# A change to a kernel

A Trainium2 kernel in Tile. Each change is traced through the code before it is run; then its result is given, and at the end why.

## The inputs

From the reference program:

~~~python
D_MODEL = 1024
BATCH = 1
SEQ = 256
DEPTH = 1
CTX_LEN = 256
GRID_W = 64
EPS = 1e-6
ATT_HEADS = 8
ATT_KV_HEADS = 2
ATT_GROUP = ATT_HEADS // ATT_KV_HEADS
HEAD_DIM = 128
ROPE_PAIRS_PER_AXIS = HEAD_DIM // 4
ROPE_THETA = 10000.0
Q_BLOCK = 128
GLA_HEADS = 4
GLA_DK = 64
GLA_DV = 128
GLA_RANK = 16
GLA_TAU = 16.0
GLA_CHUNK = 64
HY_WIDTH = 512
HY_ORDER = 2
HY_BANDS = 16
HY_EMB = 1 + 2 * HY_BANDS
HY_FFN = 64
HY_DECAY_SLOW = -math.log(1e-2) / 1.5
HY_DECAY_FAST = -math.log(1e-2) / 0.3
N_EXPERTS = 16
N_GROUPS = 4
EXPERTS_PER_GROUP = N_EXPERTS // N_GROUPS
TOP_K = 2
D_EXPERT = 512
N_BRANCH = 3
ATT_Q_W = ATT_HEADS * HEAD_DIM
ATT_KV_W = ATT_KV_HEADS * HEAD_DIM
GLA_K_W = GLA_HEADS * GLA_DK
GLA_V_W = GLA_HEADS * GLA_DV
KV_SPLITS = (ATT_KV_W, ATT_KV_W, GLA_K_W, GLA_V_W, 2 * GLA_RANK)
REST_SPLITS = (ATT_Q_W, GLA_K_W, GLA_V_W, 3 * HY_WIDTH, N_BRANCH * D_MODEL)
N_KV_COLS = sum(KV_SPLITS)
N_IN = N_KV_COLS + sum(REST_SPLITS)
DEPTH_2 = 2
PLE_DIM = 256
def setup_inputs(seed=0):
    out = dict(first_inputs(seed))
    for name, value in second_inputs(seed + 1).items():
        if name != "x":
            out[name + "_2"] = value
    return out
def setup_inputs(seed=0):
    import zlib
    import numpy as np
    out = dict(_drawn_inputs(seed))
    spreads = {}
    factors = {'q_norm_g': 8.0,
     'k_norm_g': 8.0,
     'gla_ba': 8.0,
     'gla_norm_g': 5.134,
     'hy_conv_b': 4.454,
     'hy_pos_b1': 8.0,
     'hy_sin_freq': 8.0,
     'hy_pos_b2': 5.719,
     'hy_decay': 2.85,
     'ab_q_norm_2': 8.0,
     'ab_kv_norm_2': 8.0,
     'c_subln_2': 8.0,
     'ffn_conv_b_2': 8.0}
    for name, (base, spread) in spreads.items():
        noise = np.random.default_rng([zlib.crc32(name.encode()), seed]).standard_normal(out[name].shape)
        drawn = base * np.exp(spread * noise) if base else spread * noise
        out[name] = jnp.asarray(drawn.astype(out[name].dtype))
    for name, factor in factors.items():
        out[name] = (out[name] * factor).astype(out[name].dtype)
    return out
~~~

## The kernel

This version passes the check below. Parts that the changes do not touch are left out, as marked.

~~~python
import math
from contextlib import ExitStack
import numpy as np
import concourse.bass as bass
import concourse.tile as tile
from concourse import mybir
F32 = mybir.dt.float32
F32R = mybir.dt.float32r
I32 = mybir.dt.int32
AF = mybir.ActivationFunctionType
OP = mybir.AluOpType
AX = mybir.AxisListType.X
PSUM = bass.MemoryType.PSUM
N = 256
D = 1024
CAP = 64
N_EXP = 16
ALPHA = 4 ** 0.25
LAMBDA_INIT = 0.8 - 0.6 * math.exp(-0.3)
FF = 2816
CGROUPS = {
    "base": "ident ones pick up ones16 slots prio invf_a invf_b",
# ... lines 23 to 29 left out
def shape_constants():
# ... lines 31 to 33 left out
    same = (s // 64) == (t // 64)
# ... lines 35 to 44 left out
    one["pick"] = np.tile(s % 32 == 0, (1, 128))
# ... lines 46 to 49 left out
    one["slots"] = np.tile(np.arange(64)[None, :] / 16, (128, 2))
    one["prio"] = np.tile((16 - np.arange(16))[None, :], (128, 1))
# ... lines 52 to 79 left out
    for nm, rot in (("invf_a", 16), ("invf_b", 32)):
        e = np.arange(0, rot, 2, dtype=f32) / f32(rot)
        one[nm] = np.tile((f32(1) / (f32(500000.0) ** e).astype(f32)).astype(f32)[None, :], (128, 1))
# ... lines 83 to 88 left out
    cols, groups, at, n = {}, {}, [], 0
# ... lines 90 to 99 left out
CCOLS, CSPAN, CDATA, CMASK = shape_constants()
def pack(w, kt, cols):
    k, m = w.shape
    v = w.reshape(k // (128 * kt), kt, 128, m // cols, cols)
    return np.ascontiguousarray(v.transpose(3, 0, 2, 1, 4)).reshape(-1, 128, kt * cols)
def feat(v):
    return np.ascontiguousarray(v.reshape(-1, 128).T)
def lay_out(I):
# ... lines 108 to 140 left out
    for i in range(2):
# ... lines 142 to 146 left out
        out[f"p{i}"] = np.ascontiguousarray(I["p_2"][i, 0].T)
    par = {
        "c": np.stack([feat(I["c"][0]), feat(I["c_ctx"])], 2).reshape(128, 16),
        "b_mod1": feat(I["b_mod"][0, :2048]),
        "norm1_g": feat(I["norm1_g"][0]),
        "conv_w": np.stack([feat(I["hy_conv_w"][0, j]) for j in range(3)], 1).reshape(128, 36),
        "conv_b": feat(I["hy_conv_b"][0]),
        "subln": feat(I["c_subln_2"][0]),
        "router_w": I["router_w"].reshape(8, 128, 16).transpose(1, 0, 2).reshape(128, 128),
    }
    for i in range(2):
        par[f"fconv_w{i}"] = np.stack([feat(I["ffn_conv_w_2"][i, j]) for j in range(3)], 1).reshape(128, 66)
        par[f"fconv_b{i}"] = feat(I["ffn_conv_b_2"][i])
        for k in ("ln_mix", "ln_ffn"):
            par[f"{k}_g{i}"] = feat(I[f"{k}_g_2"][i])
            par[f"{k}_b{i}"] = feat(I[f"{k}_b_2"][i])
    out["par"] = np.ascontiguousarray(np.concatenate([par[k] for k, _ in PAR], 1))
    out["pos_w1"], out["pos_w2"], out["pos_w3"] = I["hy_pos_w1"][0], I["hy_pos_w2"][0], I["hy_pos_w3"][0]
    out["pos_v"] = np.ascontiguousarray(np.stack([I["hy_pos_b1"][0], I["hy_pos_b2"][0], I["hy_sin_freq"][0]], 1))
    out["decay"] = I["hy_decay"].reshape(1, 2048)
    out["skip"] = I["hy_skip"].reshape(1, 1024)
    out["wa2"], out["ba"] = I["gla_wa2"][0].reshape(32, 256), I["gla_ba"].reshape(1, 512)
    out["b_mod2"] = I["b_mod"][:, 2048:]
    og = np.concatenate([np.arange(1, 128, 2), np.arange(0, 128, 2)])
    kg, qg = I["k_norm_g"][0], I["q_norm_g"][0]
    out["row_a"] = np.concatenate([kg[eo], kg[og], qg[eo], qg[og]])[None]
    out["gla_g"] = I["gla_norm_g"]
    out["row_b"] = np.concatenate([I["router_b"], I["ab_q_norm_2"][0], I["ab_kv_norm_2"][0]])[None]
    out["lam"] = I["c_lambda_2"].reshape(1, 256)
    out["norm2_g"] = I["norm2_g"]
    out["pos"] = I["positions_2"].reshape(2, 128).T
    for i in range(2):
        for k in ("ln_mix", "ln_ffn"):
            out[f"{k}_gb{i}"] = np.ascontiguousarray(np.concatenate([I[f"{k}_g_2"][i], I[f"{k}_b_2"][i]]))[None]
    return {k: np.ascontiguousarray(v) for k, v in out.items()}
PAR = [("c", 16), ("b_mod1", 16), ("norm1_g", 8), ("conv_w", 36), ("conv_b", 12), ("router_w", 128), ("subln", 1)]
for _i in range(2):
    PAR += [(f"fconv_w{_i}", 66), (f"fconv_b{_i}", 22)]
    for _k in ("ln_mix", "ln_ffn"):
        PAR += [(f"{_k}_g{_i}", 8), (f"{_k}_b{_i}", 8)]
ROW_A = [("kg", 128), ("kgs", 128), ("qg", 128), ("qgs", 128)]
ROW_B = [("router_b", 16), ("ab_q_g", 384), ("ab_kv_g", 256)]
def offsets(spec):
    out, n = {}, 0
    for k, w in spec:
        out[k] = slice(n, n + w)
        n += w
    return out, n
PCOLS, NPAR = offsets(PAR)
ROWS = {"row_a": offsets(ROW_A), "row_b": offsets(ROW_B)}
def stream_order():
    o = []
    def add(name, lo, hi, kt, cols, cut="k"):
        for i in range(lo, hi):
            o.append((name, i, kt, cols, cut))
    add("mod1", 0, 8, 1, 2048, None)
    add("w_kv", 0, 2, 4, 512)
    add("w_aq", 0, 4, 4, 512)
    add("w_gkq", 0, 2, 4, 512)
    add("w_gv", 0, 2, 4, 512)
    add("w_ga", 0, 1, 8, 32, "")
    m2 = 0
    for b in range(3):
        for j in range(4):
            add("w_brg", 4 * (2 - b) + j, 4 * (2 - b) + j + 1, 8, 256, "c")
            if b:
                add("mod2", m2, m2 + 1, 1, 2048, None)
                m2 += 1
            if b == 1 and j == 1:
                add("w_gog", 0, 2, 4, 512)
        if b == 0:
            add("w_br_att", 0, 4, 8, 256, "c")
            add("w_hyu", 0, 6, 8, 256, "c")
        else:
            for j in range(2):
                add("w_br_gla" if b == 1 else "w_br_hy", j, j + 1, 4, 512, "c")
                add("mod2", m2, m2 + 2, 1, 2048, None)
                m2 += 2
    add("w_out", 0, 4, 2, 1024, "c")
    for e in range(N_EXP + 1):
        if e < N_EXP:
            add("moe_gu", 4 * e, 4 * e + 4, 2, 1024, None)
        if e:
            add("moe_down", 2 * e - 2, 2 * e, 2, 1024, None)
    add("ab_c", 0, 4, 4, 336)
    add("ab_a", 0, 6, 4, 512)
    add("ab_q", 0, 2, 3, 384, "3")
    add("ab_kv", 0, 1, 2, 1024)
    add("ab_out", 0, 4, 2, 1024, "c")
    for i in range(2):
        if i:
            for n in range(4):
                add("c_qk", 2 * n, 2 * n + 2, 4, 512)
                add("c_v", n, n + 1, 8, 256)
            add("c_out", 0, 4, 2, 1024, "c")
        add(f"ple_proj{i}", 0, 1, 2, 1024)
        for j in range(11):
            add(f"ffn_gate{i}", j, j + 1, 8, 256, "c")
            add(f"ffn_up{i}", j, j + 1, 8, 256, "c")
            if j in range(1, 10):
                add(f"ffn_down{i}", j - 1, j, 2, 1024)
        add(f"ffn_down{i}", 9, 11, 2, 1024)
        add(f"ple_gate{i}", 0, 4, 4, 512)
    return o
BUFS = {"u8": 19, "u4": 8, "u2": 6, "u1": 3, "uh": 4, "us": 7}
RAW = {None: 3, "mod1": 8, "moe_gu": 9, "moe_down": 9}
PIECES = {"k": 2, "c": 2, "3": 3, "": 1}
AHEAD = {None: 3}
NEAR = 4
class Clocked:
    now = {"P": 0.0, "S": 0.0, "V": 0.0}
    there, last = {}, 0.0
    def __init__(self, engine, kind):
        self.engine, self.kind = engine, kind
    def __getattr__(self, name):
# ... lines 262 to 287 left out
    def __init__(self):
        self.jobs = []
    def add(self, gen):
        self.jobs.append([gen, max(Clocked.now["S"], Clocked.now["V"]) + 0.15])
        return gen
    def step(self):
        job = self.jobs[0]
        Clocked.last = 0.0
        if next(job[0], self) is self:
            self.jobs.pop(0)
        job[1] = Clocked.last + 0.15
    def tick(self):
        if self.jobs and Clocked.now["P"] >= self.jobs[0][1]:
            self.step()
    def finish(self, g):
        while any(j[0] is g for j in self.jobs):
            self.step()
def program(ctx, tc, A, out, dump=None):
# ... lines 306 to 308 left out
    sb = ctx.enter_context(tc.tile_pool(name="sb", bufs=1))
    pp = ctx.enter_context(tc.tile_pool(name="pp", bufs=8, space=PSUM))
    V, S, G, P = nc.vector, nc.scalar, nc.gpsimd, nc.tensor
    V, S, P = Clocked(V, "V"), Clocked(S, "S"), Clocked(P, "P")
# ... lines 313 to 315 left out
    def T(shape, name, dt=F32, tag=None):
        n = 4
        for s in shape[1:]:
            n *= s
        if tag is None:
            for t, lim in (("us", 128), ("uh", 512), ("u1", 1024), ("u2", 2048), ("u4", 4096), ("u8", 8192)):
                if n <= lim:
                    tag = t
                    break
        uid[0] += 1
        t = sb.tile(list(shape), dt, tag=tag, bufs=BUFS.get(tag, 1), name=f"{name}{uid[0]}")
        return t
    def T2(shape, name):
        n = 4 * math.prod(shape[1:])
        if n > 4096:
            return T(shape, name + "H", F32R), T(shape, name + "L", F32R)
        t = T([shape[0], 2, *shape[1:]], name, F32R)
        return t[:, 0], t[:, 1]
    def PS(name="ps"):
        uid[0] += 1
        t = pp.tile([128, 512], F32, tag="ps", bufs=8, name=f"{name}{uid[0]}")
        return t
    def mm3(ps, aH, aL, bH, bL, start, stop):
        P.matmul(ps, aH, bH, start=start, stop=False)
        P.matmul(ps, aH, bL, start=False, stop=False)
        P.matmul(ps, aL, bH, start=False, stop=stop)
    def split(h, l, src):
        S.activation(h, src, AF.Copy)
        V.tensor_tensor(l, src, h, op=OP.subtract)
    def bcast(ap, cols):
        return bass.AP(tensor=ap.tensor, offset=ap.offset, ap=[[0, 128], [1, cols]])
    def rsqrt(v, n, tag="us"):
        y = T([128, n], "rs", tag=tag)
        a = T([128, n], "rsa", tag=tag)
        V.tensor_scalar(y.bitcast(I32), v.bitcast(I32), -0.5, 1597463007.0, op0=OP.mult, op1=OP.add)
        for _ in range(3):
            V.tensor_tensor(a, y, y, op=OP.mult)
            V.scalar_tensor_tensor(a, a, -0.5, v, op0=OP.mult, op1=OP.mult)
            V.scalar_tensor_tensor(y, a, 1.5, y, op0=OP.add, op1=OP.mult)
        return y
    order = stream_order()
    pieces = [(i, u) for i, o in enumerate(order) for u in range(PIECES.get(o[4], 1))]
    raws, halves = {}, {}
    pos = {"raw": 0, "split": 0, "take": 0}
    def load(depth=None):
        at = order[pieces[min(pos["take"], len(pieces) - 1)][0]][0]
        while pos["raw"] < len(order) and len(raws) < (depth or RAW.get(at, RAW[None])):
            i = pos["raw"]
            name, b, kt, cols, _ = order[i]
            t = T([128, kt, cols], "raw", tag="u8")
            nc.sync.dma_start(t.rearrange("p k c -> p (k c)"), A[name][b])
            raws[i] = t
            pos["raw"] += 1
    def stream():
        load()
        here = pieces[pos["take"]][0]
        while pos["split"] < len(pieces) and len(halves) <= AHEAD.get(order[here][0], AHEAD[None]):
            i, u = pieces[pos["split"]]
            if i > here + NEAR:
# ... lines 375 to 391 left out
    def take(name, b, u=0):
        i, v = pieces[pos["take"]]
        assert order[i][:2] == (name, b) and u == v, (order[i], v, name, b, u)
        stream()
        pos["take"] += 1
        return halves.pop((i, u)) if order[i][4] is not None else raws.pop(i)
    side = Side()
    def lin_tok(name, first, nk, xs, mts, cols, evac, sub=None, cut=2, hold=0, ready=None):
        ps = {m: PS() for m in mts}
        at, n, kept = 0, nk * cut, []
        def go(m, w, at, last):
            c = sub.get(m, cols) if sub else cols
            kt = w[0].shape[1]
            for k in range(kt):
                h, l = xs(at + k, m)
                mm3(ps[m][:, :c], h, l, w[0][:, k, :c], w[1][:, k, :c], at + k == 0, last and k == kt - 1)
            if last:
                evac(m, ps[m])
            side.tick()
        for i in range(n):
            w = take(name, first + i // cut, i % cut)
            if i == 0 and ready:
                ready(mts[0])
            for m in mts[:1] if i < hold else mts:
                go(m, w, at, i == n - 1)
            if i < hold:
                kept.append((w, at))
            at += w[0].shape[1]
            if i == min(hold, n) - 1:
                for m in mts[1:]:
                    if ready:
                        ready(m)
                    for w, a in kept:
                        go(m, w, a, i == n - 1 and a == kept[-1][1])
                kept = []
    def lin_feat(wh, wl, j, x, ps):
        kt = wh.shape[1]
        c = slice(j * 128, j * 128 + 128)
        for k in range(kt):
            h, l = x(k)
            mm3(ps, wh[:, k, c], wl[:, k, c], h, l, k == 0, k == kt - 1)
    def feat_block(name, b, x, per=1):
        for u in range(2):
            wh, wl = take(name, b, u)
            for j in range(per):
                g = u * per + j
                if g % 2 == 0:
                    ps = PS()
                lin_feat(wh, wl, j, x, ps[:, (g % 2) * 256:(g % 2) * 256 + 256])
                side.tick()
                if g % 2:
                    yield ps
    cg = {}
    def load_consts(g, eng):
        sp = CSPAN[g]
        t = T([128, sp.stop - sp.start], "c_" + g, tag="c_base" if g == "base" else None)
        eng.dma_start(t, A["cdata"][:, sp])
        cg[g] = t
    def C(name):
        g, sl = CCOLS[name]
        return cg[g][:, sl]
    par = T([128, NPAR], "par", tag="par")
# ... lines 454 to 463 left out
    def load_row(name):
        cols, n = ROWS[name]
        t = T([128, n], name)
        S.dma_start(t, bcast(A[name], n))
        for k, c in cols.items():
            rows[k] = t[:, c]
    load_row("row_a")
    stream()
    ident = C("ident")
    def Pc(k):
        return par[:, PCOLS[k]]
    def Rc(k):
        return rows[k]
    st = {}
    def sin_of(dst, src, n, parts):
        k = T([parts, n], "sk")
        r = src
        magic = 12582912.0
        V.tensor_scalar(k, src, 1 / (2 * math.pi), magic, op0=OP.mult, op1=OP.add)
        V.tensor_scalar(k, k, magic, None, op0=OP.subtract)
        for part in turns():
            V.scalar_tensor_tensor(r, k, -part, r, op0=OP.mult, op1=OP.add)
        lim = 3.1415925
        V.tensor_scalar(r, r, lim, -lim, op0=OP.min, op1=OP.max)
        S.activation(dst, r, AF.Sin)
    def hy_filters():
# ... lines 490 to 552 left out
        E_, O_ = [], []
# ... lines 554 to 568 left out
        for w, src, base in ((0, E_, 0), (1, O_, 256)):
# ... lines 570 to 585 left out
    def mod_rows(w, k, ps):
        for j in range(4):
            P.matmul(ps[32 * j:32 * j + 32], cs[:, k], w[:, 0, j * 512:j * 512 + 512], start=k == 0, stop=k == 7)
    xnT = []
    for src in xc:
# ... lines 591 to 635 left out
    def xs_lat_ctx(k, m):
        h, l = hs[m // 2]
        c = slice((m % 2) * 128, (m % 2) * 128 + 128)
        return h[:, k, c], l[:, k, c]
    def by_k(pair):
        return lambda k: (pair[0][:, k], pair[1][:, k])
    def xs_of(pair):
        def f(k, m):
            c = slice(m * 128, m * 128 + 128)
            return pair[0][:, k, c], pair[1][:, k, c]
        return f
# ... lines 647 to 653 left out
    def attention():
        cos2, sin2 = (C(k).rearrange("p (m d) -> p m d", m=2) for k in ("cos2", "sin2"))
        tabs = {}
        for w in "kq":
# ... lines 658 to 660 left out
            tabs[w] = (a, b)
        def rms(src, nh):
            sq = T([128, nh, 128], "sq")
            V.tensor_tensor(sq, src, src, op=OP.mult)
            v = T([128, nh], "v")
            V.tensor_reduce(v, sq, axis=AX, op=OP.add)
            V.tensor_scalar(v, v, 1 / 128, 1e-6, op0=OP.mult, op1=OP.add)
            return rsqrt(v, nh)
        def rope(dst, src, w, m, nh):
            a, b = tabs[w]
            t = T([128, nh, 128], "rt")
            s4 = src.rearrange("p h (t d) -> p h t d", t=2)
            for h2 in range(2):
                V.tensor_tensor(t.rearrange("p h (t d) -> p h t d", t=2)[:, :, h2], s4[:, :, 1 - h2],
                                b[:, m, h2 * 64:h2 * 64 + 64].unsqueeze(1).to_broadcast([128, nh, 64]), op=OP.mult)
            V.tensor_tensor(dst, src, a[:, m].unsqueeze(1).to_broadcast([128, nh, 128]), op=OP.mult)
            V.tensor_tensor(dst, dst, t, op=OP.add)
# ... lines 678 to 715 left out
        def scores(h):
            qH, qL = qT[h // 2]
            for m in range(2):
                banks[h, m] = ps = PS()
                c = slice(m * 128, m * 128 + 128)
                mm3(ps, qH[:, h % 2, c], qL[:, h % 2, c], kTH[:, h // 4], kTL[:, h // 4], True, True)
        def soft(h):
            nb = []
            for m in range(2):
                nb.append(T([128, 1], "nb"))
                V.tensor_reduce(nb[m], banks[h, m], axis=AX, op=OP.max)
                V.tensor_scalar(nb[m], nb[m], rq[m][:, h:h + 1], -1.0, op0=OP.mult, op1=OP.mult)
            for m in range(2):
                e, sm = T([128, 512], "e"), T([128, 1], "sm")
                S.activation(e, banks.pop((h, m)), AF.Exp, bias=nb[m], scale=rq[m][:, h:h + 1], accum_out=sm)
                probs[h, m] = e, sm
        def norm(h):
            for m in range(2):
                e, sm = probs[h, m]
                V.reciprocal(sm, sm)
                V.tensor_scalar(e, e, sm, None, op0=OP.mult)
        def turn(h):
            pt = pts[h] = T([128, 4, 2, 128], "pT")
            for m in range(2):
                ps = PS()
                e, _ = probs.pop((h, m))
                for k in range(4):
                    P.transpose(ps[:, k * 128:k * 128 + 128], e[:, k * 128:k * 128 + 128], ident)
                S.activation(pt[:, :, m], ps.rearrange("p (k t) -> p k t", k=4), AF.Copy)
        def weigh(h):
            ps = PS()
            pt = pts.pop(h).rearrange("p k m t -> p k (m t)")
            g = slice(256 + (h // 4) * 128, 384 + (h // 4) * 128)
            for k in range(4):
                P.matmul(ps[:, :256], kv[:, k, g], pt[:, k], start=k == 0, stop=k == 3)
            if h % 2 == 0:
                pair = T2([128, 2, 256], "ya")
                ya.extend((pair[0][:, a], pair[1][:, a]) for a in range(2))
            split(*ya[h], ps[:, :256])
# ... lines 755 to 771 left out
    def ev_gkq(m, ps):
        if m < 2:
            S.activation(gkq[:, m], ps, AF.Copy)
        else:
            S.activation(cgk[:, m - 2], ps[:, :256], AF.Copy)
# ... lines 777 to 846 left out
        def add_o(h, rows, i, p, lhs, rhs, stop):
            P.matmul(po[h][rows, (2 * i + p) * 128:(2 * i + p) * 128 + 128], lhs, rhs, start=first[h], stop=stop)
            first[h] = False
# ... lines 850 to 945 left out
    def gate_cols():
        gog = T([128, 2, 512], "gog")
        lin_tok("w_gog", 0, 2, xs_of(hs[0]), range(2), 512, lambda m, ps: S.activation(gog[:, m], ps, AF.Copy))
        st["gog"] = gog
# ... lines 950 to 962 left out
    def hyena():
# ... lines 964 to 983 left out
        for o in range(2):
            YH, YL = T2([128, 4, 512], "Y")
# ... lines 986 to 1061 left out
    for b, br in ((2, "att"), (1, "gla"), (0, "hy")):
# ... lines 1063 to 1078 left out
        if br == "hy":
            mH, mL = T2([128, 8, 256], "m")
        per = 2 if br == "att" else 4
        for i in range(8 // per):
            for j, ps in enumerate(feat_block("w_br_" + br, i, ys, per // 2)):
                c = slice(per * i + 2 * j, per * i + 2 * j + 2)
                p2 = ps.rearrange("p (a t) -> p a t", a=2)
# ... lines 1086 to 1099 left out
    def lin_sq(name, xs, evac, before=()):
        ps = {(m, n): PS() for m in range(2) for n in range(2)}
        kept = []
        def go(m, n, q, w):
            for k in range(2):
                h, l = xs(2 * q + k, m)
                mm3(ps[m, n], h, l, w[0][:, k], w[1][:, k], q + k == 0, q + k == 4)
            side.tick()
        for q in range(4):
            if q in before:
                before[q]()
            for n in range(2):
                w = (n, q, take(name, q, n))
                go(0, *w)
                if q > 1:
                    kept.append(w)
                else:
                    go(1, *w)
        evac(0, [ps[0, n] for n in range(2)])
        for w in kept:
            go(1, *w)
        evac(1, [ps[1, n] for n in range(2)])
    load_row("row_b")
    g2n = T([128, D], "g2n")
    S.dma_start(g2n, bcast(A["norm2_g"], D))
    V.scalar_tensor_tensor(scale2, scale2, 1.0, g2n, op0=OP.add, op1=OP.mult)
    x1 = T([128, 2, D], "x1")
# ... lines 1127 to 1131 left out
    def ev_out(m, ps):
# ... lines 1133 to 1139 left out
        V.tensor_scalar(ss, ss, 1 / D, 1e-6, op0=OP.mult, op1=OP.add)
        r = rsqrt(ss, 1)
        h = T([128, D], "h2")
        V.scalar_tensor_tensor(h, x1[:, m], r, scale2, op0=OP.mult, op1=OP.mult)
        V.tensor_tensor(h, h, shift2, op=OP.add)
# ... lines 1145 to 1152 left out
        for k4 in range(2):
# ... lines 1154 to 1160 left out
    def R(shape, name):
        return T(shape, name, tag="us")
# ... lines 1163 to 1166 left out
    V.tensor_scalar(sc, sc, 0.5, 0.5, op0=OP.mult, op1=OP.add)
# ... lines 1168 to 1170 left out
    pr = T([128, 8, 6], "pair")
# ... lines 1172 to 1175 left out
    V.tensor_reduce(gs, pr, axis=AX, op=OP.max)
    def first_max(v, n, prio):
        shape = [128, 2, n]
        mx = R([128, 2], "fm")
        V.tensor_reduce(mx, v, axis=AX, op=OP.max)
        p = R(shape, "fp")
        V.tensor_tensor(p, v, mx.unsqueeze(2).to_broadcast(shape), op=OP.is_equal)
        V.tensor_tensor(p, p, prio.unsqueeze(1).to_broadcast(shape), op=OP.mult)
        V.tensor_reduce(mx, p, axis=AX, op=OP.max)
        V.tensor_tensor(p, p, mx.unsqueeze(2).to_broadcast(shape), op=OP.is_equal)
        return p
# ... lines 1187 to 1190 left out
    V.tensor_tensor(sel, sel, ing, op=OP.mult)
    V.tensor_scalar(ing, ing, big, -big, op0=OP.mult, op1=OP.add)
    V.tensor_tensor(sel, sel, ing, op=OP.add)
# ... lines 1194 to 1197 left out
    V.tensor_tensor(mask, oh1, oh2, op=OP.add)
    V.tensor_tensor(gates, mask, sc, op=OP.mult)
    den = R([128, 2], "den")
    V.tensor_reduce(den, gates, axis=AX, op=OP.add)
    V.reciprocal(den, den)
    V.tensor_tensor(gates, gates, den.unsqueeze(2).to_broadcast(E3), op=OP.mult)
# ... lines 1204 to 1226 left out
            def fetch(k, i):
                t = fw[turn[0] % 3]
                turn[0] += 1
                nc.sync.dma_start(t.rearrange("p k c -> p (k c)"), A["moe_" + k][i])
                return t
# ... lines 1232 to 1256 left out
    V.tensor_scalar(keep, most, float(CAP), None, op0=OP.is_le)
    V.tensor_scalar(gates, gates, keep, None, op0=OP.mult)
# ... lines 1259 to 1266 left out
    def gather(e):
# ... lines 1268 to 1270 left out
                V.tensor_scalar(dp[:, m, a].rearrange("p d s -> p (d s)"), C("slots"), rank[:, m, e + a:e + a + 1],
                                mask[:, m, e + a:e + a + 1], op0=OP.is_equal, op1=OP.mult)
# ... lines 1273 to 1296 left out
        for a in range(2):
            grouped[e + a] = (xg[:, :, a], back[:, a], gsl[:, a:a + 1])
    posi = T([128, 2], "posi", I32)
    S.dma_start(posi, A["pos"])
    posf = T([128, 2], "posf")
    V.tensor_copy(posf, posi)
    rot = {}
    for w, n in (("a", 8), ("b", 16)):
# ... lines 1305 to 1310 left out
        V.tensor_scalar(k, af, 1 / (2 * math.pi), magic, op0=OP.mult, op1=OP.add)
        V.tensor_scalar(k, k, magic, None, op0=OP.subtract)
        for part in turns():
            V.scalar_tensor_tensor(af, k, -part, af, op0=OP.mult, op1=OP.add)
        V.tensor_scalar(af, af, 3.1415925, -3.1415925, op0=OP.min, op1=OP.max)
        c2, s2 = T([128, 2, 2, n], "c2", tag="uh"), T([128, 2, 2, n], "s2", tag="uh")
        S.activation(s2[:, :, 1], ang, AF.Sin)
        V.tensor_scalar(s2[:, :, 0], s2[:, :, 1], -1.0, None, op0=OP.mult)
        S.activation(af, af, AF.Abs)
        V.tensor_scalar(af, af, -1.0, math.pi / 2, op0=OP.mult, op1=OP.add)
        S.activation(c2[:, :, 0], ang, AF.Sin)
        V.tensor_copy(c2[:, :, 1], c2[:, :, 0])
        rot[w] = (c2, s2)
    gated, hids, done = {}, {}, {}
    low, high = slice(0, 64), slice(64, 128)
    def gate_up(e, i, ps):
        w = take("moe_gu", 4 * e + i)
        for k in range(2):
            x = grouped[e][0][:, 2 * i + k]
            for a, q in enumerate((low, high)):
                P.matmul(ps[q], x, w[:, k, a * 512:a * 512 + 512], start=i + k == 0, stop=i + k == 4)
        if i == 3:
            t = T([128, 512], "gu")
            S.activation(t, ps, AF.Copy)
            gated[e] = t
    def hidden(e):
        t = gated.pop(e)
        ps = PS()
        for f in range(4):
            P.transpose(ps[:, f * 128:f * 128 + 128], t[:, f * 128:f * 128 + 128], ident)
        p4 = ps.rearrange("p (f w s) -> p f w s", f=4, w=2)
        hid = T([128, 4, 64], "hid")
        S.activation(hid, p4[:, :, 0], AF.Silu)
        V.tensor_tensor(hid, hid, p4[:, :, 1], op=OP.mult)
        hids[e] = hid
    def down(e):
        hid = hids.pop(e)
        _, back, gsl = grouped.pop(e)
        ps = PS()
        for i in range(2):
            w = take("moe_down", 2 * e + i)
            for k in range(2):
                for a, q in enumerate((low, high)):
                    P.matmul(ps[q], hid[:, 2 * i + k], w[:, k, a * 512:a * 512 + 512], start=i + k == 0, stop=i + k == 2)
        yH, yL = T2([128, 512], "y")
        y = T([128, 512], "y")
        V.scalar_tensor_tensor(y, ps, gsl, g2, op0=OP.mult, op1=OP.mult)
        split(yH, yL, y)
        done[e] = (yH, yL, back)
    def combine(e):
        yH, yL, back = done.pop(e)
        for m in range(2):
            for w, y in enumerate((yH, yL)):
                for n, q in enumerate((low, high)):
                    P.matmul(pa[m][n], back[q, m * 128:m * 128 + 128], y[q], start=False, stop=e == N_EXP - 1 and w == 1)
    side.finish(side.add(gather(0)))
    for e in range(N_EXP + 1):
        if e < N_EXP:
            if e % 2 == 0 and e + 2 < N_EXP:
                nxt = side.add(gather(e + 2))
            ps = PS()
            for i in range(4):
                gate_up(e, i, ps)
                if i == 0 and e > 1:
                    combine(e - 2)
                if i == 1 and e:
                    hidden(e - 1)
                if i > 1:
                    side.tick()
            if e % 2 and e + 1 < N_EXP:
                side.finish(nxt)
        else:
            combine(e - 2)
            hidden(e - 1)
        if e:
            down(e - 1)
    combine(N_EXP - 1)
    x = T([128, 2, D], "x2")
    def sum_x(m):
        for n in range(2):
            c = slice(n * 512, n * 512 + 512)
            if n:
                V.tensor_copy(x[:, m, c], pa[m][n])
            else:
                S.activation(x[:, m, c], pa[m][n], AF.Copy)
    def feat_tile(hl, src, m, nk, affine=None):
        c = slice(m * 128, m * 128 + 128)
        for k4 in range(0, nk, 4):
            w = min(4, nk - k4)
            ps = PS()
            for a in range(w):
                P.transpose(ps[:, a * 128:a * 128 + 128], src[:, m, (k4 + a) * 128:(k4 + a) * 128 + 128], ident)
            v = ps[:, :w * 128].rearrange("p (a t) -> p a t", a=w)
            if affine:
                t = T([128, 4, 128], "aff")
                for a in range(w):
                    k = k4 + a
                    S.activation(t[:, a], v[:, a], AF.Identity, scale=affine[0][:, k:k + 1], bias=affine[1][:, k:k + 1])
                v = t[:, :w]
            split(hl[0][:, k4:k4 + w, c], hl[1][:, k4:k4 + w, c], v)
    def to_feat(src, nk):
        hl = T2([128, nk, 256], "x")
        for m in range(2):
            feat_tile(hl, src, m, nk)
        return hl
    def rope2(v, w, m, nh):
        c2, s2 = rot[w]
        n = c2.shape[3]
        t = T([128, nh, 2, n], "rp", tag="u1")
        v4 = v.rearrange("p h (t n) -> p h t n", t=2)
        for a in range(2):
            V.tensor_tensor(t[:, :, a], v4[:, :, 1 - a], s2[:, m, a].unsqueeze(1).to_broadcast([128, nh, n]), op=OP.mult)
        V.tensor_tensor(v, v, c2[:, m].rearrange("p t n -> p (t n)").unsqueeze(1).to_broadcast([128, nh, 2 * n]), op=OP.mult)
        V.tensor_tensor(v4, v4, t, op=OP.add)
    def soft(ps, scale, e, nb, sm, add=None):
        p2 = ps.rearrange("p (m t) -> p m t", m=2)
        if add is not None:
            V.scalar_tensor_tensor(e, p2, scale, add, op0=OP.mult, op1=OP.add)
            p2, scale = e, 1.0
        V.tensor_reduce(nb, p2, axis=AX, op=OP.max)
        V.tensor_scalar(nb, nb, -scale, None, op0=OP.mult)
        for m in range(2):
            S.activation(e[:, m], p2[:, m], AF.Exp, bias=nb[:, m:m + 1], scale=scale, accum_out=sm[:, m:m + 1])
    def diagonal(r):
        n = r.shape[1]
        d = T([128, n, 128], "diag", tag="u1")
        V.reciprocal(r, r)
        for m in range(n):
            V.tensor_scalar(d[:, m], ident, r[:, m:m + 1], None, op0=OP.mult)
        return d
    def score_pair(get, p):
        banks = [PS(), PS()]
        for m in range(2):
            c = slice(m * 128, m * 128 + 128)
            for a in range(2):
                qh, ql, kh, kl = get(2 * p + a)
                mm3(banks[a][:, m * 256:m * 256 + 256], qh[:, c], ql[:, c], kh, kl, True, True)
        return banks
    def turn_head(e, d=None):
        t = T([128, 2, 256], "pp", tag="u4")
        ps = PS()
        for m in range(2):
            for k in range(2):
                o, i = ps[:, (k * 2 + m) * 128:(k * 2 + m) * 128 + 128], e[:, m, k * 128:k * 128 + 128]
                if d is None:
                    P.transpose(o, i, ident)
                else:
                    P.matmul(o, i, d[:, m], start=True, stop=True)
        S.activation(t, ps.rearrange("p (k t) -> p k t", k=2), AF.Copy)
        return t
    def pair_attention(get, scale, add, v, y, base):
        probs, pts = {}, {}
        yH, yL = y
        def weigh(p):
            ps = PS()
            for k in range(2):
                for a in range(2):
                    c = slice(p * 128 + a * 64, p * 128 + a * 64 + 64)
                    P.matmul(ps[a * 64:a * 64 + 64, :256], v[:, k, c], pts[2 * p + a][:, k], start=k == 0, stop=k == 1)
            split(yH[:, base + p], yL[:, base + p], ps[:, :256])
# ... lines 1471 to 1488 left out
    def load_p(i):
        pt = T([128, 2, 256], "pt")
        S.dma_start(pt, A[f"p{i}"].rearrange("(k p) t -> p k t", p=128))
        hl = T2([128, 2, 256], "p")
        split(*hl, pt)
        return hl
    def ple_proj(i, p):
        o = T([128, 2, D], "pq")
        ws = [take(f"ple_proj{i}", 0, k) for k in range(2)]
        for m in range(2):
            for n in range(2):
                ps = PS("pq")
                for k in range(2):
                    h, l = xs_of(p)(k, m)
                    c = slice(n * 512, n * 512 + 512)
                    mm3(ps, h, l, ws[k][0][:, 0, c], ws[k][1][:, 0, c], k == 0, k == 1)
                S.activation(o[:, m, n * 512:n * 512 + 512], ps, AF.Copy)
        return o
    def mixer_ab(x, evac):
        load_consts("win", S)
        p = load_p(0)
        lnc = C("lnc").rearrange("p (m t) -> p m t", m=2)
        xf = T2([128, 8, 256], "x")
        xs = xs_of(xf)
        def ready(m):
            sum_x(m)
            feat_tile(xf, x, m, 8)
# ... lines 1516 to 1532 left out
        def ev_qk(n, m, ps):
            S.activation(qk[n][:, m], ps, AF.Copy)
            rope2(qk[n][:, m].rearrange("p (h d) -> p h d", h=8)[:, :, :16], "a", m, 8)
# ... lines 1536 to 1545 left out
        def get_a(h):
            q = slice((h % 2) * 64, (h % 2) * 64 + 64)
            return qT[0][q, h // 2], qT[1][q, h // 2], kT[0][q, h // 2], kT[1][q, h // 2]
# ... lines 1549 to 1571 left out
        for t in (qb.rearrange("p m (h d) -> p m h d", h=8), kb):
# ... lines 1573 to 1581 left out
            bT += [h_, l_]
        jb = side.add(pair_attention(lambda h: [t[:, h] for t in bT], 96 ** -0.5, None, vb.rearrange("p m h d -> p m (h d)"), y, 4))
        side.tick()
        side.finish(ja)
        st["p"] = p
        lin_sq("ab_out", xs_of(y), evac, {2: lambda: side.finish(jb)})
        dump("abH", y[0])
    def mixer_c(x, evac):
        xf = T2([128, 8, 256], "x")
        xs = xs_of(xf)
        lam, sg = (lambda t: (t[:, 0:1], t[:, 1:2]))(T([128, 2], "lam"))
        pr = T([128, 2, 64], "lamp")
        lp = T([128, 256], "lamv")
        S.dma_start(lp, bcast(A["lam"], 256))
        lp = lp.rearrange("p (a b d) -> p a b d", a=2, b=2)
        V.tensor_tensor(pr, lp[:, :, 0], lp[:, :, 1], op=OP.mult)
        l2 = T([128, 2], "lam2")
        V.tensor_reduce(l2, pr, axis=AX, op=OP.add)
        S.activation(l2, l2, AF.Exp)
        V.scalar_tensor_tensor(lam, l2[:, 1:2], -LAMBDA_INIT, l2[:, 0:1], op0=OP.add, op1=OP.subtract)
        V.tensor_scalar(sg, Pc("subln"), 1.0 - LAMBDA_INIT, None, op0=OP.mult)
        yH, yL = T2([128, 8, 256], "yc")
        def attention(n, qk, vc):
            def get(j):
                h, q = j // 2, slice((j % 2) * 64, (j % 2) * 64 + 64)
                return qk[0][q, h], qk[1][q, h], qk[0][q, 2 + h], qk[1][q, 2 + h]
            nb, sm = (lambda t: (t[:, 0], t[:, 1]))(T([128, 2, 2, 2, 2], "sm"))
            banks = [ps for h in range(2) for ps in score_pair(get, h)]
            es = [T([128, 2, 2, 256], "pe") for _ in range(2)]
            for j, ps in enumerate(banks):
                a, h = j % 2, j // 2
                soft(ps, 0.125, es[h][:, a], nb[:, a, h], sm[:, a, h])
            yield
            V.reciprocal(sm[:, 1], sm[:, 1])
            V.scalar_tensor_tensor(sm[:, 1], sm[:, 1], lam, sm[:, 0], op0=OP.mult, op1=OP.mult)
            for h, e in enumerate(es):
                for m in range(2):
                    V.scalar_tensor_tensor(e[:, 0, m], e[:, 1, m], sm[:, 1, h, m:m + 1], e[:, 0, m], op0=OP.mult, op1=OP.add)
            sq = T([128, 2, 2], "s2")
            V.scalar_tensor_tensor(sq, sm[:, 0], 1e-5, sm[:, 0], op0=OP.mult, op1=OP.mult)
            yield
            pts = [turn_head(e[:, 0]) for e in es]
            yield
            ps = PS("oc")
            for h, pt in enumerate(pts):
                for m in range(2):
                    c = slice((2 * m + h) * 128, (2 * m + h) * 128 + 128)
                    for k in range(2):
                        P.matmul(ps[:, c], pt[:, k, m * 128:m * 128 + 128], vc[:, k, h * 128:h * 128 + 128], start=k == 0, stop=k == 1)
            o, o2 = (T([128, 4, 128], w) for w in ("oc", "oc2"))
            S.activation(o.rearrange("p h d -> p (h d)"), ps, AF.Copy)
            S.activation(o2.rearrange("p h d -> p (h d)"), ps, AF.Square)
            v = T([128, 4], "cv")
            V.tensor_reduce(v, o2, axis=AX, op=OP.add)
            v2 = v.rearrange("p (m h) -> p m h", m=2)
            V.scalar_tensor_tensor(v2, v2, 1 / 128, sq.rearrange("p h m -> p m h"), op0=OP.mult, op1=OP.add)
            r = rsqrt(v, 4)
            V.tensor_tensor(o, o, r.unsqueeze(2).to_broadcast([128, 4, 128]), op=OP.mult)
            yield
            ps = PS()
            for h in range(2):
                for m in range(2):
                    P.transpose(ps[:, h * 256 + m * 128:h * 256 + m * 128 + 128], o[:, 2 * m + h], ident)
            k, p2 = slice(2 * n, 2 * n + 2), ps.rearrange("p (a t) -> p a t", a=2)
            S.activation(yH[:, k], p2, AF.Copy, scale=sg)
            V.scalar_tensor_tensor(yL[:, k], p2, sg, yH[:, k], op0=OP.mult, op1=OP.subtract)
        jobs = []
        def ready(m):
            feat_tile(xf, x, m, 8)
        for n in range(4):
            qk, vc = T([128, 2, 512], "qk"), T([128, 2, 256], "vc")
            lin_tok("c_qk", 2 * n, 2, xs, range(2), 512, lambda m, ps: S.activation(qk[:, m], ps, AF.Copy),
                    hold=0 if n else 4, ready=None if n else ready)
            for m in range(2):
                rope2(qk[:, m].rearrange("p (h d) -> p h d", d=64)[:, :, :16], "a", m, 8)
            lin_tok("c_v", n, 1, xs, range(2), 256, lambda m, ps: S.activation(vc[:, m], ps[:, :256], AF.Copy))
            if n == 3:
                st["p"] = load_p(1)
            if n > 1:
                side.finish(jobs[n - 2])
            jobs.append(side.add(attention(n, to_feat(qk, 4), vc)))
        lin_sq("c_out", xs_of((yH, yL)), evac, {q: lambda q=q: side.finish(jobs[q]) for q in range(4)})
        dump("ycH", yH)
    def norm_rows(v, m):
        bs = T([128, 2, 6], "bs")
        for n in range(2):
            V.bn_stats(bs[:, n], v[:, m, n * 512:n * 512 + 512])
        mv = T([128, 2], "mv")
        V.bn_aggr(mv, bs)
        w = T([128, 1], "var")
        V.tensor_scalar(w, mv[:, 1:2], 1e-5, None, op0=OP.add)
        r = rsqrt(w, 1)
        V.tensor_scalar(v[:, m], v[:, m], mv[:, 0:1], r, op0=OP.subtract, op1=OP.mult)
    def layer(x, kind, i, run):
        v = T([128, 2, D], "v")
        def evac(m, ps):
            for n in range(2):
                c = slice(n * 512, n * 512 + 512)
                V.scalar_tensor_tensor(v[:, m, c], x[:, m, c], ALPHA, ps[n], op0=OP.mult, op1=OP.add)
            norm_rows(v, m)
        run(evac)
        gb = T([128, 2, D], "gb")
        S.dma_start(gb.rearrange("p a d -> p (a d)"), bcast(A[f"{kind}_gb{i}"], 2 * D))
        f = T2([128, 8, 256], "x")
        def feats(m):
            feat_tile(f, v, m, 8, (Pc(f"{kind}_g{i}"), Pc(f"{kind}_b{i}")))
        def rest(m):
            V.tensor_tensor(v[:, m], v[:, m], gb[:, 0], op=OP.mult)
            V.tensor_tensor(v[:, m], v[:, m], gb[:, 1], op=OP.add)
        return v, f, feats, rest
    def ffn(i, xf, evac):
        pd = [[PS("pd") for _ in range(2)] for _ in range(2)]
        fw = Pc(f"fconv_w{i}").rearrange("p (j c) -> p j c", j=3)
        fb = Pc(f"fconv_b{i}")
        hid, ws = {}, {}
        def down(j, m, k):
            hH, hL = hid[j]
            if (j, k) not in ws:
                ws[j, k] = take(f"ffn_down{i}", j, k)
            wh, wl = ws[j, k]
            c = slice(m * 128, m * 128 + 128)
            for n in range(2):
                v = slice(n * 512, n * 512 + 512)
                mm3(pd[m][n], hH[:, k, c], hL[:, k, c], wh[:, 0, v], wl[:, 0, v], j == 0 and k == 0, j == 10 and k == 1)
            if m:
                ws.pop((j, k))
        for j in range(11):
            pq = [ps for w in ("gate", "up") for ps in feat_block(f"ffn_{w}{i}", j, by_k(xf))]
            c = T([128, 2, 256], "fc")
            for a in range(2):
                u, d, q = pq[0][:, a * 256:a * 256 + 256], c[:, a], 2 * j + a
                S.activation(d, u, AF.Identity, bias=fb[:, q:q + 1], scale=fw[:, 1, q:q + 1])
                V.scalar_tensor_tensor(d[:, 1:], u[:, :255], fw[:, 0, q:q + 1], d[:, 1:], op0=OP.mult, op1=OP.add)
                V.scalar_tensor_tensor(d[:, :255], u[:, 1:], fw[:, 2, q:q + 1], d[:, :255], op0=OP.mult, op1=OP.add)
            S.activation(c, c, AF.Gelu_apprx_tanh)
            V.tensor_tensor(c, c, pq[1].rearrange("p (a t) -> p a t", a=2), op=OP.mult)
            hid[j] = T2([128, 2, 256], "fh")
            split(*hid[j], c)
            if 0 < j < 10:
                for k in range(2):
                    for m in range(2):
                        down(j - 1, m, k)
        for j, m, k in ((9, 0, 0), (9, 0, 1), (9, 1, 0), (10, 0, 0), (10, 0, 1), (9, 1, 1), (10, 1, 0), (10, 1, 1)):
            down(j, m, k)
            if (j, k) == (10, 1):
                evac(m, pd[m])
    for i in range(2):
        x, xf, feats, rest = layer(x, "ln_mix", i, lambda evac: (mixer_c if i else mixer_ab)(x, evac))
        feats(0)
        pq = ple_proj(i, st.pop("p"))
        feats(1)
        for m in range(2):
            rest(m)
        dump(f"xa{i}", x)
        x, xf, feats, rest = layer(x, "ln_ffn", i, lambda evac: ffn(i, xf, evac))
        def ready(m):
            feats(m)
            rest(m)
        def evac(m, n, ps):
            c = slice(n * 512, n * 512 + 512)
            s = T([128, 512], "sig")
            S.activation(s, ps, AF.Sigmoid)
            V.tensor_tensor(s, s, pq[:, m, c], op=OP.mult)
            V.tensor_tensor(x[:, m, c], x[:, m, c], s, op=OP.add)
            if i == 1:
                nc.sync.dma_start(out[0, m * 128:m * 128 + 128, c], x[:, m, c])
        for n in range(2):
            lin_tok(f"ple_gate{i}", 2 * n, 2, xs_of(xf), range(2), 512, lambda m, ps: evac(m, n, ps),
                    hold=0 if n else 4, ready=None if n else ready)
        dump(f"xp{i}", x)
def turns():
    c1 = 6.28125
    c2 = float((np.float32(2 * math.pi - c1).view(np.uint32) & np.uint32(0xFFFFF000)).view(np.float32))
    return c1, c2, 2 * math.pi - c1 - c2
def build(nc, arrays, dump_outs=None):
    A = {k: nc.dram_tensor("in_" + k, a.shape, mybir.dt.from_np(a.dtype), kind="ExternalInput").ap() for k, a in arrays.items()}
    out = nc.dram_tensor("out_0_dram", (1, N, D), F32, kind="ExternalOutput").ap()
    with tile.TileContext(nc) as tc, ExitStack() as ctx:
        program(ctx, tc, A, out, dump_outs(nc) if dump_outs else None)
def kernel(**inputs):
    import concourse.bacc as bacc
    from concourse.bass_utils import run_bass_kernel_spmd
    arrays = lay_out({k: np.asarray(v) for k, v in inputs.items()})
    nc = bacc.Bacc("TRN2", target_bir_lowering=False, num_devices=1)
    build(nc, arrays)
    r = run_bass_kernel_spmd(nc, [{"in_" + k: v for k, v in arrays.items()}], core_ids=[0])
    return r.results[0]["out_0_dram"]
~~~

## The check

Each version is built for the chip and then run in the instruction-level simulator with its race detector on. The run must end, and the outputs must be finite and agree with the reference within bounds. A version can fail by a data race, a semaphore race, a deadlock, NaN or inf, wrong values, a read of memory that it has not written, or a refusal by the build. The simulator fills memory that was never written with NaN and refuses most reads of bytes that still belong to an earlier tile. Tile gives a tile its slot at its first write; tiles of one tag take their slots in the order in which the code first writes them, while other ready work may be reordered; a deadlock over slots is found when the kernel is built.

## Change 1, to the kernel above

~~~diff
--- before.py
+++ after.py
@@ -157,9 +157,6 @@
     for i in range(2):
         par[f"fconv_w{i}"] = np.stack([feat(I["ffn_conv_w_2"][i, j]) for j in range(3)], 1).reshape(128, 66)
         par[f"fconv_b{i}"] = feat(I["ffn_conv_b_2"][i])
-        for k in ("ln_mix", "ln_ffn"):
-            par[f"{k}_g{i}"] = feat(I[f"{k}_g_2"][i])
-            par[f"{k}_b{i}"] = feat(I[f"{k}_b_2"][i])
     out["par"] = np.ascontiguousarray(np.concatenate([par[k] for k, _ in PAR], 1))
     out["pos_w1"], out["pos_w2"], out["pos_w3"] = I["hy_pos_w1"][0], I["hy_pos_w2"][0], I["hy_pos_w3"][0]
     out["pos_v"] = np.ascontiguousarray(np.stack([I["hy_pos_b1"][0], I["hy_pos_b2"][0], I["hy_sin_freq"][0]], 1))
@@ -182,8 +179,6 @@
 PAR = [("c", 16), ("b_mod1", 16), ("norm1_g", 8), ("conv_w", 36), ("conv_b", 12), ("router_w", 128), ("subln", 1)]
 for _i in range(2):
     PAR += [(f"fconv_w{_i}", 66), (f"fconv_b{_i}", 22)]
-    for _k in ("ln_mix", "ln_ffn"):
-        PAR += [(f"{_k}_g{_i}", 8), (f"{_k}_b{_i}", 8)]
 ROW_A = [("kg", 128), ("kgs", 128), ("qg", 128), ("qgs", 128)]
 ROW_B = [("router_b", 16), ("ab_q_g", 384), ("ab_kv_g", 256)]
 def offsets(spec):
@@ -353,6 +348,14 @@
             V.scalar_tensor_tensor(a, a, -0.5, v, op0=OP.mult, op1=OP.mult)
             V.scalar_tensor_tensor(y, a, 1.5, y, op0=OP.add, op1=OP.mult)
         return y
+    def rsqrt1(v, eps):
+        w, y, a = (T([128, 1], "rs") for _ in range(3))
+        V.tensor_scalar(w, v, eps, -0.5, op0=OP.add, op1=OP.mult)
+        V.tensor_scalar(y.bitcast(I32), w.bitcast(I32), -0.5, 519526879.0, op0=OP.mult, op1=OP.add)
+        for _ in range(3):
+            V.tensor_scalar(a, y, y, w, op0=OP.mult, op1=OP.mult)
+            V.scalar_tensor_tensor(y, a, 1.5, y, op0=OP.add, op1=OP.mult)
+        return y
     order = stream_order()
     pieces = [(i, u) for i, o in enumerate(order) for u in range(PIECES.get(o[4], 1))]
     raws, halves = {}, {}
@@ -1108,6 +1111,8 @@
         for q in range(4):
             if q in before:
                 before[q]()
+            if q == 2 and "prepare" in st:
+                st.pop("prepare")()
             for n in range(2):
                 w = (n, q, take(name, q, n))
                 go(0, *w)
@@ -1321,6 +1326,17 @@
         S.activation(c2[:, :, 0], ang, AF.Sin)
         V.tensor_copy(c2[:, :, 1], c2[:, :, 0])
         rot[w] = (c2, s2)
+    lam, sg = (lambda t: (t[:, 0:1], t[:, 1:2]))(T([128, 2], "lam"))
+    pr = T([128, 2, 64], "lamp", tag="u1")
+    lp = T([128, 256], "lamv")
+    S.dma_start(lp, bcast(A["lam"], 256))
+    lp = lp.rearrange("p (a b d) -> p a b d", a=2, b=2)
+    V.tensor_tensor(pr, lp[:, :, 0], lp[:, :, 1], op=OP.mult)
+    l2 = T([128, 2], "lam2")
+    V.tensor_reduce(l2, pr, axis=AX, op=OP.add)
+    S.activation(l2, l2, AF.Exp)
+    V.scalar_tensor_tensor(lam, l2[:, 1:2], -LAMBDA_INIT, l2[:, 0:1], op0=OP.add, op1=OP.subtract)
+    V.tensor_scalar(sg, Pc("subln"), 1.0 - LAMBDA_INIT, None, op0=OP.mult)
     gated, hids, done = {}, {}, {}
     low, high = slice(0, 64), slice(64, 128)
     def gate_up(e, i, ps):
@@ -1393,7 +1409,7 @@
                 V.tensor_copy(x[:, m, c], pa[m][n])
             else:
                 S.activation(x[:, m, c], pa[m][n], AF.Copy)
-    def feat_tile(hl, src, m, nk, affine=None):
+    def feat_tile(hl, src, m, nk):
         c = slice(m * 128, m * 128 + 128)
         for k4 in range(0, nk, 4):
             w = min(4, nk - k4)
@@ -1401,12 +1417,6 @@
             for a in range(w):
                 P.transpose(ps[:, a * 128:a * 128 + 128], src[:, m, (k4 + a) * 128:(k4 + a) * 128 + 128], ident)
             v = ps[:, :w * 128].rearrange("p (a t) -> p a t", a=w)
-            if affine:
-                t = T([128, 4, 128], "aff")
-                for a in range(w):
-                    k = k4 + a
-                    S.activation(t[:, a], v[:, a], AF.Identity, scale=affine[0][:, k:k + 1], bias=affine[1][:, k:k + 1])
-                v = t[:, :w]
             split(hl[0][:, k4:k4 + w, c], hl[1][:, k4:k4 + w, c], v)
     def to_feat(src, nk):
         hl = T2([128, nk, 256], "x")
@@ -1589,17 +1599,6 @@
     def mixer_c(x, evac):
         xf = T2([128, 8, 256], "x")
         xs = xs_of(xf)
-        lam, sg = (lambda t: (t[:, 0:1], t[:, 1:2]))(T([128, 2], "lam"))
-        pr = T([128, 2, 64], "lamp")
-        lp = T([128, 256], "lamv")
-        S.dma_start(lp, bcast(A["lam"], 256))
-        lp = lp.rearrange("p (a b d) -> p a b d", a=2, b=2)
-        V.tensor_tensor(pr, lp[:, :, 0], lp[:, :, 1], op=OP.mult)
-        l2 = T([128, 2], "lam2")
-        V.tensor_reduce(l2, pr, axis=AX, op=OP.add)
-        S.activation(l2, l2, AF.Exp)
-        V.scalar_tensor_tensor(lam, l2[:, 1:2], -LAMBDA_INIT, l2[:, 0:1], op0=OP.add, op1=OP.subtract)
-        V.tensor_scalar(sg, Pc("subln"), 1.0 - LAMBDA_INIT, None, op0=OP.mult)
         yH, yL = T2([128, 8, 256], "yc")
         def attention(n, qk, vc):
             def get(j):
@@ -1662,33 +1661,28 @@
             jobs.append(side.add(attention(n, to_feat(qk, 4), vc)))
         lin_sq("c_out", xs_of((yH, yL)), evac, {q: lambda q=q: side.finish(jobs[q]) for q in range(4)})
         dump("ycH", yH)
-    def norm_rows(v, m):
-        bs = T([128, 2, 6], "bs")
-        for n in range(2):
-            V.bn_stats(bs[:, n], v[:, m, n * 512:n * 512 + 512])
-        mv = T([128, 2], "mv")
-        V.bn_aggr(mv, bs)
-        w = T([128, 1], "var")
-        V.tensor_scalar(w, mv[:, 1:2], 1e-5, None, op0=OP.add)
-        r = rsqrt(w, 1)
-        V.tensor_scalar(v[:, m], v[:, m], mv[:, 0:1], r, op0=OP.subtract, op1=OP.mult)
     def layer(x, kind, i, run):
         v = T([128, 2, D], "v")
+        halves = (slice(0, 512), slice(512, 1024))
+        def prepare():
+            st["gb"] = gb = T([128, 2, D], "gb")
+            nc.sync.dma_start(gb.rearrange("p a d -> p (a d)"), bcast(A[f"{kind}_gb{i}"], 2 * D))
         def evac(m, ps):
-            for n in range(2):
-                c = slice(n * 512, n * 512 + 512)
+            gb = st["gb"]
+            bs = T([128, 2, 6], "bs")
+            for n, c in enumerate(halves):
                 V.scalar_tensor_tensor(v[:, m, c], x[:, m, c], ALPHA, ps[n], op0=OP.mult, op1=OP.add)
-            norm_rows(v, m)
+                V.bn_stats(bs[:, n], v[:, m, c])
+            mv = T([128, 2], "mv")
+            V.bn_aggr(mv, bs)
+            r = rsqrt1(mv[:, 1:2], 1e-5)
+            for c in halves:
+                V.scalar_tensor_tensor(v[:, m, c], v[:, m, c], mv[:, 0:1], gb[:, 0, c], op0=OP.subtract, op1=OP.mult)
+                V.scalar_tensor_tensor(v[:, m, c], v[:, m, c], r, gb[:, 1, c], op0=OP.mult, op1=OP.add)
+        st["prepare"] = prepare
         run(evac)
-        gb = T([128, 2, D], "gb")
-        S.dma_start(gb.rearrange("p a d -> p (a d)"), bcast(A[f"{kind}_gb{i}"], 2 * D))
         f = T2([128, 8, 256], "x")
-        def feats(m):
-            feat_tile(f, v, m, 8, (Pc(f"{kind}_g{i}"), Pc(f"{kind}_b{i}")))
-        def rest(m):
-            V.tensor_tensor(v[:, m], v[:, m], gb[:, 0], op=OP.mult)
-            V.tensor_tensor(v[:, m], v[:, m], gb[:, 1], op=OP.add)
-        return v, f, feats, rest
+        return v, f, lambda m: feat_tile(f, v, m, 8)
     def ffn(i, xf, evac):
         pd = [[PS("pd") for _ in range(2)] for _ in range(2)]
         fw = Pc(f"fconv_w{i}").rearrange("p (j c) -> p j c", j=3)
@@ -1706,6 +1700,8 @@
             if m:
                 ws.pop((j, k))
         for j in range(11):
+            if j == 9:
+                st.pop("prepare")()
             pq = [ps for w in ("gate", "up") for ps in feat_block(f"ffn_{w}{i}", j, by_k(xf))]
             c = T([128, 2, 256], "fc")
             for a in range(2):
@@ -1726,17 +1722,12 @@
             if (j, k) == (10, 1):
                 evac(m, pd[m])
     for i in range(2):
-        x, xf, feats, rest = layer(x, "ln_mix", i, lambda evac: (mixer_c if i else mixer_ab)(x, evac))
+        x, xf, feats = layer(x, "ln_mix", i, lambda evac: (mixer_c if i else mixer_ab)(x, evac))
         feats(0)
         pq = ple_proj(i, st.pop("p"))
         feats(1)
-        for m in range(2):
-            rest(m)
         dump(f"xa{i}", x)
-        x, xf, feats, rest = layer(x, "ln_ffn", i, lambda evac: ffn(i, xf, evac))
-        def ready(m):
-            feats(m)
-            rest(m)
+        x, xf, feats = layer(x, "ln_ffn", i, lambda evac: ffn(i, xf, evac))
         def evac(m, n, ps):
             c = slice(n * 512, n * 512 + 512)
             s = T([128, 512], "sig")
@@ -1747,7 +1738,7 @@
                 nc.sync.dma_start(out[0, m * 128:m * 128 + 128, c], x[:, m, c])
         for n in range(2):
             lin_tok(f"ple_gate{i}", 2 * n, 2, xs_of(xf), range(2), 512, lambda m, ps: evac(m, n, ps),
-                    hold=0 if n else 4, ready=None if n else ready)
+                    hold=0 if n else 4, ready=None if n else feats)
         dump(f"xp{i}", x)
 def turns():
     c1 = 6.28125
~~~

### Trace

1. The diff, in order.
- `lay_out` and `PAR`: the eight 8-column `ln_*` entries go from `par`, 64 columns or 256 bytes per partition.
- `rsqrt1`: new, three `[128, 1]` tiles of tag `us`.
- `lin_sq`: at `q == 2` it pops and calls `st["prepare"]`.
- `lam`/`sg` block: moves from `mixer_c` to before the experts; `pr` gets tag `u1`.
- `feat_tile`: loses `affine` and the `aff` tile.
- `layer`: `gb` (tag `u8`) is loaded by `prepare` through `nc.sync`; `evac` now applies gain and bias; `norm_rows` and `rest` go.
- `ffn`: calls `prepare` at `j == 9`.
- Main loop: three-value unpacking, `ready=feats`.

2. The `par` layout. `PCOLS` and `NPAR` come from `offsets(PAR)`, and the array is concatenated over the same `PAR`, so columns stay aligned. Is a removed name still read? The printed users were the two `Pc(f"{kind}_g{i}")`/`_b` reads in `feats`, both gone. `fconv_*`, `subln` and the rest keep their names. The `_gb{i}` arrays are still written by `lay_out`. This closes.

3. The seed in `rsqrt1`. `w = -(v+eps)/2`. Its int32 reading is -2^31 + bits(v+eps) - 2^23. Times -0.5 this gives 1073741824 + 4194304 - bits/2. Adding 519526879 gives 1597463007 - bits/2, since 1073741824 + 4194304 + 519526879 = 1597463007. That is the old seed. The Trainium skill's Vector engine page says integers are computed in fp32, exact only below 2^24. Near 2^31 the spacing is 128 or 256, a relative seed error around 2^-15, which three Newton trips absorb.

4. The Newton trip. `V.tensor_scalar(a, y, y, w, mult, mult)` gives y·y·w = -0.5·v·y². Then `(a + 1.5) * y` is the usual update. Operand legality: `y` and `w` are fp32 `[128, 1]` pointer scalars; the skill requires two such scalars to share a dtype, and they do. Is a same-engine read-after-write of `y` as pointer scalar stale? The DRAIN does not cover it, but these are Tile tiles, and `y` is a tracked operand that Tile orders with a semaphore. The bitcast view was already tracked in `rsqrt`. Closed.

5. The algebra in `evac`. Both halves are written and `bn_stats` run on each before `bn_aggr`. First op: `(v - mean) * g`; second: `(that) * r + b`. Shapes are `[128, 512]` against `gb[:, 0, c]` and `gb[:, 1, c]`, matching the gain-then-bias concatenation in `lay_out`. In place with equal patterns. Two SBUF tensors both start at partition 0, so the quadrant hang condition does not arise. Old feature path was transpose then scale and bias per feature; the new one transposes already affine rows. Both give the same value up to rounding.

6. Who writes `gb` before `evac`? Layer `ln_mix`: `st["prepare"] = prepare`, then `run` enters `ab_out` or `c_out` through `lin_sq`, which pops at `q == 2`, before `evac(0, ...)`. Layer `ln_ffn`: `ffn` pops at `j == 9`, before `down`'s final `evac`. Four layers, four pops. The earlier `w_out` use of `lin_sq`, if any, finds no key. `evac` reads `st["gb"]` after the matching store. The DMA of 2·1024 elements fills `[128, 2048]` exactly. `halves` in `layer` is local, so `stream`'s dictionary is untouched.

7. Order of `rest` against consumers. Formerly `x` became affine in `rest`; now `v` is affine before `feats`. `ffn` reads `xf` and its residual `x` as before. The ple `evac` adds to `x[:, m, c]` after `feats(m)` has transposed; Tile tracks the write after read.

8. `u8` slots, 19. At `c_out`, `q == 2`: `x` 1, `yH`/`yL` 2, job 3 features 1, `gb` 1, raws 3, prepared and held pieces about 4 + 4, then `v` 1: 17. At `ab_out` the same without the job, with whatever hidden window tile remains: similar. In `ffn`'s tail: `x` 1, `pq` 1, `gb` 1, raws 3, halves 4, four `ffn_down` pieces, `xf` 2, `v` 1: 17. `f` is first written only after the residual and held pieces die. Piece size inside `stream` is not printed; with `T2` a 4096-byte piece takes one 8192-byte slot. No cycle appears. `gb` behind weight loads on the sync queue waits only for slots with earlier readers.

9. `uh` and `u1`. `rot` keeps four `uh` tiles, all of `BUFS["uh"]`. Would `pr`, 512 bytes, deadlock there? Its default tag would be `uh`, but `tag="u1"` is given. `lp` (1024 bytes) also takes `u1`; two of three slots, both released by the `pr` multiply and the reduce, before `gather(0)` and `hid`. A long-lived hidden `u1` pair would be needed to block it; none is printed.

10. `us`, 7 slots. `lam` now lives through the experts, `mixer_ab` and the first `ffn`. Experts: printed gather inputs `rank`, `mask`, perhaps `gates`; up to two `gsl` generations, since `gather(e + 2)` can run before `down(e)`; plus `lam`: six at most if each is `us`. It fits, with a margin of one, and `gather`'s allocations are left out. Evacuation: `bs`, `mv`, `w`, `y`, `a`, `lam`: six. `mixer_c` attention: `lam`, `sm`, `sq`, `v`, `rs`, `rsa`: six, unchanged. `pair_attention` and `mixer_ab` allocations are partly left out.

11. Names. `lam` and `sg` are closure reads in `mixer_c`'s `attention`. No printed top-level line rebinds them. The router's `pr` has its last printed use in `gs`, before the rebinding. `Pc("subln")` stays in `PAR`. The four-column-style reads of `sg` as activation scale and pointer scalar are as before.

12. Weighing. Arithmetic, the magic constant, prepare/pop pairing and lifetimes all close. The riskiest new access is the read of `gb` in `evac`, closed by `st.pop("prepare")()` ahead of both evacuation paths. What remains is slot pressure on `us` from the longer life of `lam` in hidden code, which would appear as a deadlock in the build. The forecast is a pass.

Verdict before the run: it passes the check (chance of passing: 83 in 100).

### Result

The version passed the check.

## Why change 1 passed

A near version deadlocked:

~~~text
DeadlockException: Deadlock detected!
Tile lamp687_5542 (needed by I-5545, InstTensorTensor from kernel.py::280) is waiting for a slot of tag 'uh' of pool 'sb' (bufs=4); all of that tag's slots are held by c2680_5515, c2684_5533, s2681_5516, s2685_5534.
Tile raw721_5730 (needed by I-5731, InstDMACopy from kernel.py::369) is waiting for a slot of tag 'u8' of pool 'sb' (bufs=19); all of that tag's slots are held by h2H604_3929, h2L605_3930, raw611_3936, raw614_3968, raw617_4000, raw628_4096, raw629_4098, raw630_4100, raw631_4102, raw632_4104, raw633_4106, raw699_5612, raw700_5618, raw702_5629, raw707_5657, raw708_5663, raw711_5677, raw713_5701, raw720_5724.
[cut]
~~~

From that version to this one:

~~~diff
--- before.py
+++ after.py
@@ -1112,4 +1112,6 @@
             if q in before:
                 before[q]()
+            if q == 2 and "prepare" in st:
+                st.pop("prepare")()
             for n in range(2):
                 w = (n, q, take(name, q, n))
@@ -1326,5 +1328,5 @@
         rot[w] = (c2, s2)
     lam, sg = (lambda t: (t[:, 0:1], t[:, 1:2]))(T([128, 2], "lam"))
-    pr = T([128, 2, 64], "lamp")
+    pr = T([128, 2, 64], "lamp", tag="u1")
     lp = T([128, 256], "lamv")
     S.dma_start(lp, bcast(A["lam"], 256))
@@ -1662,9 +1664,10 @@
     def layer(x, kind, i, run):
         v = T([128, 2, D], "v")
-        gb = T([128, 2, D], "gb")
         halves = (slice(0, 512), slice(512, 1024))
+        def prepare():
+            st["gb"] = gb = T([128, 2, D], "gb")
+            nc.sync.dma_start(gb.rearrange("p a d -> p (a d)"), bcast(A[f"{kind}_gb{i}"], 2 * D))
         def evac(m, ps):
-            if m == 0:
-                S.dma_start(gb.rearrange("p a d -> p (a d)"), bcast(A[f"{kind}_gb{i}"], 2 * D))
+            gb = st["gb"]
             bs = T([128, 2, 6], "bs")
             for n, c in enumerate(halves):
@@ -1677,4 +1680,5 @@
                 V.scalar_tensor_tensor(v[:, m, c], v[:, m, c], mv[:, 0:1], gb[:, 0, c], op0=OP.subtract, op1=OP.mult)
                 V.scalar_tensor_tensor(v[:, m, c], v[:, m, c], r, gb[:, 1, c], op0=OP.mult, op1=OP.add)
+        st["prepare"] = prepare
         run(evac)
         f = T2([128, 8, 256], "x")
@@ -1697,4 +1701,6 @@
                 ws.pop((j, k))
         for j in range(11):
+            if j == 9:
+                st.pop("prepare")()
             pq = [ps for w in ("gate", "up") for ps in feat_block(f"ffn_{w}{i}", j, by_k(xf))]
             c = T([128, 2, 256], "fc")
~~~

The weak place is the moved `lam` block. `T([128, 2, 64], "lamp")` is 512 bytes, so by default it takes tag `uh`, which has 4 slots. Just above it, two trips of `for w, n in (("a", 8), ("b", 16))` write a `c2` and an `s2` each with `tag="uh"`, and `rot` keeps all four for `rope2` in the mixers.

Within this block the near version lacked only the tag; its `gb` load was also placed differently. Its message has `lamp687_5542` waiting on `uh`, held by two `c2` and two `s2`. In this version `tag="u1"` sends `pr` to a tag with three slots, of which `lp` takes one.

In the unchanged kernel the block stood inside `mixer_c`, after `mixer_ab`. The "b" tables' readers had been issued by then, so their slots could come free.

The cycle likely closes through code order: `l2` and `lam` are first written after `lamp`, later `us` tiles queue behind them, and the rotations need data made after that. The `u8` wait of `raw721_5730` is likely a consequence.

The deciding rule comes from the settings of the check and the message: a tile waits for a slot of its own tag, and a cycle of such waits is refused. The near version's other `gb` placement is not named in the printed part of the message. Whether it alone would pass was not run.

On a chip. No chip run of this version is shown, and a pass in the simulator leaves that open.

The trace in hindsight. The forecast was right. Step 9 decided it: it counted four `rot` tiles in `uh`, asked whether `pr` would deadlock there, and closed it with `tag="u1"`.

Step 3 puts the integer "Near 2^31". For v+eps near 1 it is -1090519040, just past 2^30 in magnitude, with spacing 128; the seed sum 1597463007 recounts correctly.

Step 11's "four-column-style reads of `sg`" is false: `sg` is `t[:, 1:2]`, one column.

Step 12 ranks the `gb` read as riskiest, yet the printed near failure is `lamp`.

The sums of 17 in step 8 recount, but its piece size rested on unprinted `stream`. Step 10 guessed at `gather`'s tiles, and step 9 at hidden `u1` tiles. The pass settles that no slot cycle exists in `us`, `u1` or `u8`.

To carry over. When a block of small temporaries is moved earlier in a Tile kernel whose helper, like `T` here, picks the tag by size, work out each tile's default tag from its byte size and count which long-lived tiles hold that tag's slots at the new place.
